# A change to a kernel

A Trainium2 kernel in Tile for eight cores. Each change is traced through the code before it is run; then its result is given, and at the end why.

## The inputs

From the reference program:

~~~python
D_MODEL = 1024
BATCH = 1
SEQ = 1024
DEPTH = 1
CHUNK = 64
Q_BLOCK = 128
N_HEADS_ATTN = 8
HEAD_DIM = 64
V_HEAD_DIM = 2 * HEAD_DIM
QK_WIDTH = N_HEADS_ATTN * 2 * HEAD_DIM
ATTN_WIDTH = N_HEADS_ATTN * V_HEAD_DIM
POOL_WINDOWS = (2, 4, 8, 16)
N_POOL_GROUPS = len(POOL_WINDOWS)
POOL_WIDTH = D_MODEL
POOL_GROUP_WIDTH = POOL_WIDTH // N_POOL_GROUPS
N_BRANCHES = 2
IN_WIDTH = 2 * QK_WIDTH + ATTN_WIDTH + POOL_WIDTH + N_BRANCHES * D_MODEL
D_FF = 4 * D_MODEL
NUM_BUCKETS = 32
MAX_DISTANCE = 128
NORM_EPS = 1e-6
SUBLN_EPS = 1e-5
NEG_INF = -1e30
kernel_name = "chunk_causal_diffattn_pool_gated_hybrid"
_drawn_inputs = setup_float32
def setup_float32(seed: int = 0) -> dict:
    key = jax.random.key(0)
    ks = jax.random.split(key, 20)
    f32 = jnp.float32
    nrm = lambda k, shape, s: jax.random.normal(k, shape, f32) * s
    return {
        "x": nrm(ks[0], (BATCH, SEQ, D_MODEL), 1.0),
        "ln_mix_g": 1.0 + nrm(ks[1], (DEPTH, D_MODEL), 0.02),
        "w_in": nrm(ks[2], (DEPTH, D_MODEL, IN_WIDTH), D_MODEL ** -0.5),
        "rel_bias_table": nrm(ks[3], (NUM_BUCKETS, N_HEADS_ATTN), 0.5),
        "lambda_q1": nrm(ks[4], (DEPTH, HEAD_DIM), 0.1),
        "lambda_k1": nrm(ks[5], (DEPTH, HEAD_DIM), 0.1),
        "lambda_q2": nrm(ks[6], (DEPTH, HEAD_DIM), 0.1),
        "lambda_k2": nrm(ks[7], (DEPTH, HEAD_DIM), 0.1),
        "subln_g": 1.0 + nrm(ks[8], (DEPTH, V_HEAD_DIM), 0.02),
        "w_proj_attn": nrm(ks[9], (DEPTH, ATTN_WIDTH, D_MODEL), ATTN_WIDTH ** -0.5),
        "w_pool_grp": nrm(ks[10], (DEPTH, N_POOL_GROUPS, POOL_GROUP_WIDTH, POOL_GROUP_WIDTH), POOL_GROUP_WIDTH ** -0.5),
        "pool_scale": 1.0 + nrm(ks[11], (DEPTH, POOL_WIDTH), 0.02),
        "w_proj_pool": nrm(ks[12], (DEPTH, POOL_WIDTH, D_MODEL), POOL_WIDTH ** -0.5),
        "w_out": nrm(ks[13], (DEPTH, D_MODEL, D_MODEL), D_MODEL ** -0.5),
        "ln_mlp_g": 1.0 + nrm(ks[14], (DEPTH, D_MODEL), 0.02),
        "w_mlp_up": nrm(ks[15], (DEPTH, D_MODEL, D_FF), D_MODEL ** -0.5),
        "w_mlp_down": nrm(ks[16], (DEPTH, D_FF, D_MODEL), D_FF ** -0.5),
        "ln_final_g": 1.0 + nrm(ks[17], (D_MODEL,), 0.02),
    }
def setup_float32(seed=0):
    import zlib
    import numpy as np
    out = dict(_drawn_inputs(seed))
    spreads = {}
    factors = {'ln_mix_g': 2.938,
     'lambda_k1': 4.504,
     'lambda_q2': 4.8,
     'subln_g': 53.491,
     'pool_scale': 17.472,
     'ln_mlp_g': 10.74,
     'ln_final_g': 8.198}
    for name, (base, spread) in spreads.items():
        noise = np.random.default_rng([zlib.crc32(name.encode()), seed]).standard_normal(out[name].shape)
        drawn = base * np.exp(spread * noise) if base else spread * noise
        out[name] = __import__('jax').numpy.asarray(drawn.astype(out[name].dtype))
    for name, factor in factors.items():
        out[name] = (out[name] * factor).astype(out[name].dtype)
    return out
def setup_inputs():
    return {k: jnp.asarray(v).astype(jnp.bfloat16) for k, v in setup_float32(0).items()}
~~~

## The kernel

This version passes the check below.

~~~python
import math
import numpy as np
import ml_dtypes
from concourse import mybir, bass
from concourse.libnrt import PhysicalAddress, get_dma_mask_from_physical, logical_to_physical_core_id
from concourse.kernels.custom_comms.operand import DstId, remote_transfer
BF = mybir.dt.bfloat16
F32 = mybir.dt.float32
ALU = mybir.AluOpType
ACTF = mybir.ActivationFunctionType
AX = mybir.AxisListType
GR = [list(range(8))]
P = 128
EPS = 1e-6
SUB_EPS = 1e-5
LAM_INIT = 0.8 - 0.6 * math.exp(-0.3 * 0)
def input_shard_spec():
    c = ("core_a", "core_b", "hbm")
    return {"rel_bias_table": (None, c)}
def _bucket(rel):
    nb, max_exact = 16, 8
    out = []
    for r in rel:
        n = abs(int(r))
        b = nb if r > 0 else 0
        if n < max_exact:
            out.append(b + n)
        else:
            v = np.log(np.float32(n) / np.float32(max_exact)) / np.float32(math.log(128 / max_exact)) * np.float32(nb - max_exact)
            out.append(b + min(max_exact + int(np.float32(v)), nb - 1))
    return out
def _onehot():
    rel = [n - 255 for n in range(384)]
    m = np.zeros((32, 384), np.float32)
    for n, b in enumerate(_bucket(rel)):
        m[b, n] += 1.0
        m[15, n] -= 1.0
    return m
def _band():
    t = np.zeros((8, 128, 4, 128), np.float32)
    tp, tt = np.meshgrid(np.arange(128), np.arange(128), indexing="ij")
    eye = np.eye(128, dtype=np.float32)
    for c in range(8):
        w = (2, 4, 8, 16)[c // 2]
        inside = (tt - tp >= 0) & (tt - tp < w)
        t[c, :, 0] = inside / w - eye
        t[c, :, 1] = (tt + 128 - tp < w) / w
        first = inside / np.minimum(tt + 1, w) - eye
        hi = first.astype(ml_dtypes.bfloat16).astype(np.float32)
        t[c, :, 2] = hi
        t[c, :, 3] = first - hi
    return t.reshape(8 * 128, 512).astype(ml_dtypes.bfloat16)
def _cores(arm):
    lg = arm.logical
    me = lg % 8
    node4 = arm.node_id_4 & 1
    phys = [logical_to_physical_core_id(lg - me + r, node4, trn_type="TRN2") for r in range(8)]
    return me, phys
def _a2a(tc, cc, sem, src, dst):
    for arm in tc.SwitchCoreId([mybir.EngineType.Pool], n=256):
        me, phys = _cores(arm)
        masks = [get_dma_mask_from_physical(phys[me], phys[r]) for r in range(8)]
        taken, tr = 0, []
        for r in sorted(range(8), key=lambda r: bin(masks[r]).count("1")):
            free = masks[r] & ~taken
            eng = [e for e in range(16) if free >> e & 1][:2]
            m = sum(1 << e for e in eng)
            taken |= m
            pa = PhysicalAddress.from_phys(phys[r])
            tr.append(remote_transfer(dst_ids=[DstId(rid=pa.rid, pnc=pa.pnc)], dma_engine_mask=m,
                                      remote_sem=cc.sems[sem].sem, src=src[:, r, :], dst=dst[:, me, :]))
        cc.remote_dma_fused(tr)
    cc.wait_inc(cc.sems[sem], 16, acquire=[dst[:]])
def _send0(tc, cc, sem, src, dst, waits=(), done=()):
    for arm in tc.SwitchCoreId([mybir.EngineType.Pool], n=256):
        me, phys = _cores(arm)
        m = get_dma_mask_from_physical(phys[me], phys[0])
        eng = [e for e in range(16) if m >> e & 1][:8]
        pa = PhysicalAddress.from_phys(phys[0])
        cc.remote_dma_fused([remote_transfer(dst_ids=[DstId(rid=pa.rid, pnc=pa.pnc)],
                                             dma_engine_mask=sum(1 << e for e in eng),
                                             remote_sem=cc.sems[sem].sem, src=src, dst=dst(me))],
                            local_sem=cc.sems[-1])
        if me == 0:
            for k, t in waits:
                cc.wait_inc(cc.sems[k], 64, acquire=[t[:]])
        if done:
            cc.wait_inc(cc.sems[-1], 8 * len(done), acquire_for_writing=list(done), block_collective=True)
def kernel(tc, ins, outs):
    nc = tc.nc
    out = outs[0]
    V, S, G, T, SP = nc.vector, nc.scalar, nc.gpsimd, nc.tensor, nc.sync
    ident_d = nc.inline_tensor(np.eye(128).astype(ml_dtypes.bfloat16), name="c_ident")
    flip_d = nc.inline_tensor(np.ascontiguousarray(np.eye(128)[::-1]).astype(ml_dtypes.bfloat16), name="c_flip")
    oh_d = nc.inline_tensor(_onehot().astype(ml_dtypes.bfloat16), name="c_onehot")
    band_d = nc.inline_tensor(_band(), name="c_band")
    x_d = ins["x"][0]
    win_d = ins["w_in"][0].rearrange("(k p) (s c) -> p k s c", p=P, s=6)
    with tc.sbuf_pool(name="keep", bufs=1) as kp, \
         tc.sbuf_pool(name="wts", bufs=13) as wp, \
         tc.sbuf_pool(name="work", bufs=2) as wk, \
         tc.sbuf_pool(name="small", bufs=4) as sp4, \
         tc.psum_pool(name="ps", bufs=2) as pp, \
         nc.allow_non_contiguous_dma(reason="small strided loads"), \
         nc.allow_low_precision(reason="bf16 operands"), \
         tc.manual_schedule():
        early = tc.sbuf_pool(name="early", bufs=1, side="right")
        ep = early.__enter__()
        xt = [ep.tile([P, 1024], BF, name=f"x{i}") for i in range(8)]
        win = [ep.tile([P, 8, P], BF, name=f"win{s}") for s in range(4)]
        wg = ep.tile([P, 8, 256], BF, name="wg")
        ident = kp.tile([P, P], BF, name="ident")
        flip = kp.tile([P, P], BF, name="flip")
        g1 = kp.tile([P, 8], BF, name="g1")
        tab = kp.tile([32, 1], BF, name="tab")
        oh = ep.tile([32, 384], BF, name="oh")
        for i in range(4):
            SP.dma_start(out=xt[i][:], in_=x_d[i * P:(i + 1) * P, :])
        G.dma_start(out=ident[:], in_=ident_d[:, :])
        G.dma_start(out=tab[:], in_=ins["rel_bias_table"][:, :])
        G.dma_start(out=oh[:], in_=oh_d[:, :])
        G.dma_start(out=g1[:], in_=ins["ln_mix_g"][0].rearrange("(k p) -> p k", p=P))
        G.dma_start(out=flip[:], in_=flip_d[:, :])
        pid = SP.partition_id()
        for s in range(3):
            SP.dma_start(out=win[s][:], in_=win_d[:, :, s, bass.ds(pid * P, P)])
        for i in range(4, 8):
            SP.dma_start(out=xt[i][:], in_=x_d[i * P:(i + 1) * P, :])
        warm = wk.tile([P, 1024], BF, name="at")
        V.memset(warm[:], 0.0)
        one = kp.tile([P, 1], F32, name="one")
        V.memset(one[:], 1.0)
        S.activation(out=one[:], in_=one[:], func=ACTF.Exp)
        def heat(n, cols=512):
            wps = pp.tile([P, 512], F32, name="mm")
            for _ in range(n):
                T.matmul(out=wps[:, :cols], lhsT=warm[:, 0:P], rhs=warm[:, :cols], start=True, stop=True)
        heat(12)
        bsb = kp.tile([1, 384], BF, name="bsb")
        hank = kp.tile([P, 256], BF, name="hank")
        bv = bsb[0:1, :]
        hsrc = bass.AP(tensor=bv.tensor, offset=bv.offset, ap=[[bv.ap[0][0], 1], [1, P], [1, 256]])
        def ld_hank():
            bps = pp.tile([P, 384], F32, name="mm")
            T.matmul(out=bps[0:1, :], lhsT=tab[:], rhs=oh[:], start=True, stop=True)
            S.copy(out=bsb[:], in_=bps[0:1, :])
            SP.dma_start(out=hank[:], in_=hsrc)
        mhalf = kp.tile([P, 1], F32, name="mhalf")
        V.memset(mhalf[:], -0.5)
        qz = ep.tile([P, 2, 1024], BF, name="qz")
        V.memset(qz[64:128, 0, :], 0.0)
        V.memset(qz[0:64, 1, :], 0.0)
        hT = ep.tile([P, 8, 1024], BF, name="hT")
        kT = ep.tile([P, 1024], BF, name="kT")
        vt = ep.tile([P, 8, P], BF, name="vt")
        ut = ep.tile([P, 8, P], BF, name="ut")
        ssq = kp.tile([P, 8, 2], F32, name="ssq")
        ms = kp.tile([P, 8], F32, name="ms")
        rs = kp.tile([P, 8], F32, name="rs")
        sqa = wk.tile([P, 1024], BF, name="p0")
        sqv = wk.tile([P, 1024], BF, name="p1")
        def stats(i):
            S.activation(out=sqa[:, 0:512], in_=xt[i][:, 0:512], func=ACTF.Square, scale=1.0 / 32, accum_out=ssq[:, i, 0:1])
            V.scalar_tensor_tensor(out=sqv[:, 0:512], in0=xt[i][:, 512:1024], scalar=1.0 / 1024, in1=xt[i][:, 512:1024], op0=ALU.mult, op1=ALU.mult, accum_out=ssq[:, i, 1:2])
        def rstd(i):
            V.scalar_tensor_tensor(out=ms[:, i:i + 1], in0=ssq[:, i, 0:1], scalar=EPS, in1=ssq[:, i, 1:2], op0=ALU.add, op1=ALU.add)
            G.tensor_tensor(out=rs[:, i:i + 1], in0=ms[:, i:i + 1], in1=mhalf[:], op=ALU.pow)
        def scale_x(i):
            V.tensor_scalar(out=xt[i][:], in0=xt[i][:], scalar1=rs[:, i:i + 1], scalar2=None, op0=ALU.mult)
        def trans(i, act):
            tp = pp.tile([P, 8, P], BF, name="tp")
            for k in range(8):
                T.transpose(out=tp[:, k, :], in_=xt[i][:, k * P:(k + 1) * P], identity=ident[:])
            if act:
                S.copy(out=hT[:, :, i * P:(i + 1) * P], in_=tp[:])
            else:
                V.tensor_copy(out=hT[:, :, i * P:(i + 1) * P], in_=tp[:])
        def fold(eng, w, c, k0=0, k1=8):
            eng.tensor_tensor(out=w[:, k0:k1, :], in0=w[:, k0:k1, :], in1=g1[:, k0:k1].unsqueeze(2).to_broadcast([P, k1 - k0, c]), op=ALU.mult)
        def pj(w, n):
            ps = pp.tile([P, 512], F32, name="mm")
            for k in range(8):
                T.matmul(out=ps[:], lhsT=w[:, k, :], rhs=hT[:, k, n * 512:(n + 1) * 512], start=(k == 0), stop=(k == 7))
            return ps
        def pj_q(n):
            sl = slice(n * 512, (n + 1) * 512)
            ps = pj(win[0], n)
            S.mul(out=qz[0:64, 0, sl], in_=ps[0:64, :], mul=0.125)
            S.mul(out=qz[64:128, 1, sl], in_=ps[64:128, :], mul=0.125)
        def pj_k(n):
            ps = pj(win[1], n)
            S.copy(out=kT[:, n * 512:(n + 1) * 512], in_=ps[:])
        def pj_tok(w, dst, n):
            ps = pp.tile([P, 4, P], F32, name="mm")
            for b in range(4):
                t0 = (n * 4 + b) * P
                for k in range(8):
                    T.matmul(out=ps[:, b, :], lhsT=hT[:, k, t0:t0 + P], rhs=w[:, k, :], start=(k == 0), stop=(k == 7))
            V.tensor_copy(out=dst[:, n * 4:(n + 1) * 4, :], in_=ps[:])
        stats(0)
        rstd(0)
        stats(1)
        rstd(1)
        scale_x(0)
        stats(2)
        rstd(2)
        scale_x(1)
        stats(3)
        trans(0, True)
        heat(1)
        rstd(3)
        scale_x(2)
        trans(1, False)
        scale_x(3)
        ld_hank()
        lamv = ep.tile([P, 4, 64], BF, name="lamv")
        for j, n in enumerate(("lambda_q1", "lambda_k1", "lambda_q2", "lambda_k2")):
            SP.dma_start(out=lamv[:, j, :], in_=ins[n][0].partition_broadcast(P))
        gsub = kp.tile([P, 1], BF, name="gsub")
        SP.dma_start(out=gsub[:], in_=ins["subln_g"][0].rearrange("(p o) -> p o", o=1))
        SP.dma_start(out=win[3][:], in_=win_d[:, :, 3, bass.ds(pid * P, P)])
        SP.dma_start(out=wg[:], in_=ins["w_in"][0].rearrange("(k p) c -> p k c", p=P)[:, :, bass.ds(pid * 256 + 4096, 256)])
        band = ep.tile([P, 4, P], BF, name="band")
        SP.dma_start(out=band[:], in_=band_d[bass.ds(pid * P, P), :].rearrange("p (a t) -> p a t", a=4))
        psc = kp.tile([P, 8], BF, name="psc")
        SP.dma_start(out=psc[:], in_=ins["pool_scale"][0].rearrange("(k p) -> p k", p=P))
        gm = kp.tile([P, 8], BF, name="gm")
        SP.dma_start(out=gm[:], in_=ins["ln_mlp_g"][0].rearrange("(k p) -> p k", p=P))
        wgrp = kp.tile([P, 4, 2, 256], BF, name="wgrp")
        SP.dma_start(out=wgrp[:], in_=ins["w_pool_grp"][0].rearrange("g (h p) d -> p g h d", p=P))
        xo = kp.tile([P, 1024], BF, name="xo")
        SP.dma_start(out=xo[:], in_=x_d[bass.ds(pid * P, P), :])
        gf = kp.tile([P, 1024], BF, name="gf")
        SP.dma_start(out=gf[:], in_=ins["ln_final_g"][:].partition_broadcast(P))
        def ld_cols(ap, j):
            return ap.rearrange("(k p) c -> p k c", p=P)[:, :, j * 512:(j + 1) * 512], [8, 512]
        def ld_rows(ap, j):
            return ap.rearrange("(k p) c -> p k c", p=P)[:, j * 4:(j + 1) * 4, :], [4, 1024]
        views = ([ld_cols(ins["w_proj_pool"][0], j) for j in range(2)] + [ld_cols(ins["w_proj_attn"][0], j) for j in range(2)]
                 + [ld_cols(ins["w_out"][0], j) for j in range(2)] + [ld_cols(ins["w_mlp_up"][0], j) for j in range(8)]
                 + [ld_rows(ins["w_mlp_down"][0], j) for j in range(8)])
        big = []
        def load(upto):
            first = len(big)
            for view, shape in views[first:upto]:
                t = wp.tile([P] + shape, BF, name="big")
                if first and len(big) == first:
                    G.memset(t[:, 0, 0:2], 0.0)
                SP.dma_start(out=t[:], in_=view)
                big.append(t)
        load(6)
        fold(G, win[0], P, 0, 4)
        fold(G, win[0], P, 4, 8)
        trans(2, True)
        heat(1)
        trans(3, False)
        fold(V, win[1], P)
        fold(G, win[2], P)
        for i in (4, 5):
            stats(i)
            rstd(i)
        pj_q(0)
        scale_x(4)
        scale_x(5)
        for i in (6, 7):
            stats(i)
            rstd(i)
        pj_k(0)
        trans(4, True)
        trans(5, False)
        lt = ep.tile([P, 64], F32, name="lt")
        ls = kp.tile([P, 2], F32, name="ls")
        for j in range(2):
            V.scalar_tensor_tensor(out=lt[:], in0=lamv[:, 2 * j, :], scalar=1.0, in1=lamv[:, 2 * j + 1, :], op0=ALU.mult, op1=ALU.mult, accum_out=ls[:, j:j + 1])
        V.memset(hank[64:128, 192:256], -1e30)
        le = kp.tile([P, 2], F32, name="le")
        S.activation(out=le[:], in_=ls[:], func=ACTF.Exp)
        scale_x(6)
        scale_x(7)
        pj_tok(win[2], vt, 0)
        fold(G, win[3], P)
        fold(G, wg, 256)
        nlam = kp.tile([P, 1], F32, name="nlam")
        V.scalar_tensor_tensor(out=nlam[:], in0=le[:, 1:2], scalar=-LAM_INIT, in1=le[:, 0:1], op0=ALU.add, op1=ALU.subtract)
        gsubf = kp.tile([P, 1], F32, name="gsubf")
        V.tensor_scalar(out=gsubf[:], in0=gsub[:], scalar1=1.0 - LAM_INIT, scalar2=None, op0=ALU.mult)
        srcz = kp.tile([P, 8, P], BF, name="srcz")
        dstz = kp.tile([P, 8, P], BF, name="dstz")
        srcg = kp.tile([P, 8, 256], BF, name="srcg")
        dstg = kp.tile([P, 8, 256], BF, name="dstg")
        oT = kp.tile([P, 8, P], BF, name="oT")
        def half_T(w, n, evac):
            box = []
            def u0():
                box.append(pp.tile([P, 512], F32, name="mm"))
                for k in range(4):
                    T.matmul(out=box[0][:], lhsT=w[:, k, :], rhs=hT[:, k, n * 512:(n + 1) * 512], start=(k == 0), stop=False)
            def u1():
                for k in range(4, 8):
                    T.matmul(out=box[0][:], lhsT=w[:, k, :], rhs=hT[:, k, n * 512:(n + 1) * 512], start=False, stop=(k == 7))
                return lambda: evac(box[0], n)
            return [u0, u1]
        def half_tok(w, dst, n):
            box = []
            def part(b0):
                for b in (b0, b0 + 1):
                    t0 = (n * 4 + b) * P
                    for k in range(8):
                        T.matmul(out=box[0][:, b, :], lhsT=hT[:, k, t0:t0 + P], rhs=w[:, k, :], start=(k == 0), stop=(k == 7))
            def u0():
                box.append(pp.tile([P, 4, P], F32, name="mm"))
                part(0)
            def u1():
                part(2)
                return lambda: S.copy(out=dst[:, n * 4:(n + 1) * 4, :], in_=box[0][:])
            return [u0, u1]
        def ev_q(ps, n):
            sl = slice(n * 512, (n + 1) * 512)
            S.mul(out=qz[0:64, 0, sl], in_=ps[0:64, :], mul=0.125)
            S.mul(out=qz[64:128, 1, sl], in_=ps[64:128, :], mul=0.125)
        def ev_k(ps, n):
            S.copy(out=kT[:, n * 512:(n + 1) * 512], in_=ps[:])
        def ev_g(j):
            def ev(ps, n):
                S.activation(out=srcg[:, n * 4:(n + 1) * 4, j * P:(j + 1) * P], in_=ps[:].rearrange("p (b t) -> p b t", t=P), func=ACTF.Tanh, scale=0.5)
            return ev
        def pj_z(n):
            def u():
                ps = pp.tile([P, 4, P], F32, name="mm")
                for b in range(4):
                    t = n * 4 + b
                    mats = [(t, 2), (t, 3)] if t == 0 else [(t, 0), (t - 1, 1)]
                    for e, (tb, m) in enumerate(mats):
                        T.matmul(out=ps[:, b, :], lhsT=ut[:, tb, :], rhs=band[:, m, :], start=(e == 0), stop=(e == 1))
                return lambda: S.copy(out=srcz[:, n * 4:(n + 1) * 4, :], in_=ps[:])
            return [u]
        zz = kp.tile([P, 8, P], BF, name="zz")
        def grp(h):
            def u():
                ps = pp.tile([P, 4, P], F32, name="mm")
                for q in range(4):
                    g, d = 2 * h + q // 2, q % 2
                    for e in range(2):
                        T.matmul(out=ps[:, q, :], lhsT=wgrp[:, g, e, d * P:(d + 1) * P], rhs=dstz[:, 2 * g + e, :], start=(e == 0), stop=(e == 1))
                return lambda: V.tensor_tensor(out=zz[:, 4 * h:4 * h + 4, :], in0=ps[:], in1=psc[:, 4 * h:4 * h + 4].unsqueeze(2).to_broadcast([P, 4, P]), op=ALU.mult)
            return [u]
        def gated(dst, h, ps, r0):
            V.scalar_tensor_tensor(out=dst.rearrange("p (a j) t -> p a (j t)", j=2), in0=dstg[:, r0 + 2 * h:r0 + 2 + 2 * h, :], scalar=1.0,
                                   in1=ps[:].rearrange("p (a j) t -> p a (j t)", j=2), op0=ALU.add, op1=ALU.mult)
        pmx = {}
        def half_P(h):
            def u0():
                pmx[h] = pp.tile([P, 4, P], F32, name="mm")
                proj_half(big[h], zz, pmx[h], 0, 2)
            def u1():
                proj_half(big[h], zz, pmx[h], 2, 4)
            return [u0, u1]
        def proj_half(w, rhs, ps, b0=0, b1=4):
            for b in range(b0, b1):
                for k in range(8):
                    T.matmul(out=ps[:, b, :], lhsT=w[:, k, b * P:(b + 1) * P], rhs=rhs[:, k, :], start=(k == 0), stop=(k == 7))
        oR = kp.tile([P, 8, P], BF, name="oR")
        coll = tc.collective(replica_groups=GR, shared_outs=[dstz[:], dstg[:], oR[:]], sems=3)
        cc = coll.__enter__()
        st = {}
        def qk(i, c):
            L = (i + 1) * P
            if c == 0:
                st[i] = dict(nm=sp4.tile([P, 2], F32, name="nm"), l=sp4.tile([P, 2], F32, name="lsum"), p=[None, None])
            s = st[i]
            sp = pp.tile([P, 1024], F32, name="S")
            b0 = max(0, (i - 1) * P)
            for n0 in range(0, L, 512):
                n1 = min(n0 + 512, L)
                lo, hi = max(n0, b0), n1
                has_b = hi > lo
                T.matmul(out=sp[:, n0:n1], lhsT=qz[:, c, i * P:(i + 1) * P], rhs=kT[:, n0:n1], start=True, stop=not has_b)
                if has_b:
                    h0 = lo - (i - 1) * P
                    T.matmul(out=sp[:, lo:hi], lhsT=flip[:], rhs=hank[:, h0:h0 + hi - lo], start=False, stop=True)
            V.tensor_reduce(out=s["nm"][:, c:c + 1], in_=sp[:, :L], op=ALU.max, axis=AX.X, negate=True)
            s["p"][c] = pt = wk.tile([P, 1024], BF, name=f"p{c}")
            def ex():
                S.activation(out=pt[:, :L], in_=sp[:, :L], func=ACTF.Exp, bias=s["nm"][:, c:c + 1], accum_out=s["l"][:, c:c + 1])
            return ex
        def combine(i):
            s, L = st[i], (i + 1) * P
            r1 = sp4.tile([P, 1], F32, name="r1")
            V.reciprocal(out=r1[:], in_=s["l"][:, 1:2])
            sc = sp4.tile([P, 1], F32, name="sc")
            V.scalar_tensor_tensor(out=sc[:], in0=r1[:], scalar=nlam[:], in1=s["l"][:, 0:1], op0=ALU.mult, op1=ALU.mult)
            s["a"] = at = wk.tile([P, 1024], BF, name="at")
            V.scalar_tensor_tensor(out=at[:, :L], in0=s["p"][1][:, :L], scalar=sc[:], in1=s["p"][0][:, :L], op0=ALU.mult, op1=ALU.add)
        def turn(i):
            s = st[i]
            tp = pp.tile([P, 8, P], BF, name="tp")
            for j in range(i + 1):
                T.transpose(out=tp[:, j, :], in_=s["a"][:, j * P:(j + 1) * P], identity=ident[:])
            s["aT"] = aT = wk.tile([P, 8, P], BF, name="aT")
            S.copy(out=aT[:, :i + 1, :], in_=tp[:, :i + 1, :])
        def pv(i):
            s = st[i]
            op = pp.tile([P, P], F32, name="tp")
            for j in range(i + 1):
                T.matmul(out=op[:], lhsT=s["aT"][:, j, :], rhs=vt[:, j, :], start=(j == 0), stop=(j == i))
            s["oss"] = oss = sp4.tile([P, 1], F32, name="oss")
            oj = wk.tile([P, P], BF, name="oj")
            S.activation(out=oj[:], in_=op[:], func=ACTF.Square, accum_out=oss[:])
            s["op"] = op
        def onrm(i):
            s, oss = st[i], st[i]["oss"]
            e2 = sp4.tile([P, 1], F32, name="e2")
            V.tensor_scalar(out=e2[:], in0=s["l"][:, 0:1], scalar1=s["l"][:, 0:1], scalar2=SUB_EPS, op0=ALU.mult, op1=ALU.mult)
            om = sp4.tile([P, 1], F32, name="om")
            V.scalar_tensor_tensor(out=om[:], in0=oss[:], scalar=1.0 / P, in1=e2[:], op0=ALU.mult, op1=ALU.add)
            orr = sp4.tile([P, 1], F32, name="orr")
            G.tensor_tensor(out=orr[:], in0=om[:], in1=mhalf[:], op=ALU.pow)
            s["orr"] = orr
        def onorm(i):
            s = st[i]
            s["on"] = on = sp4.tile([P, P], BF, name="on")
            V.tensor_scalar(out=on[:], in0=s["op"][:], scalar1=s["orr"][:], scalar2=None, op0=ALU.mult)
        def oturn(i):
            s = st[i]
            tp2 = pp.tile([P, P], BF, name="tp")
            T.transpose(out=tp2[:], in_=s["on"][:], identity=ident[:])
            S.mul(out=oT[:, i, :], in_=tp2[:], mul=gsubf[:])
        units = (half_T(win[0], 1, ev_q) + half_T(win[1], 1, ev_k) + half_tok(win[2], vt, 1) + half_tok(win[3], ut, 0) + half_tok(win[3], ut, 1)
                 + half_T(wg[:, :, 0:P], 0, ev_g(0)) + pj_z(0) + pj_z(1) + half_T(wg[:, :, 0:P], 1, ev_g(0))
                 + half_T(wg[:, :, P:2 * P], 0, ev_g(1)) + half_T(wg[:, :, P:2 * P], 1, ev_g(1)))
        units += grp(0) + grp(1)
        units2 = half_P(0) + half_P(1)
        plan = {0: (2, 1), 1: (2, 1), 2: (2, 1), 3: (2, 1), 7: (2, 2), 6: (2, 1), 5: (1, 2)}
        def fill(n):
            ev = []
            for _ in range(n):
                e = units.pop(0)()
                if e:
                    ev.append(e)
            return ev
        order = (0, 1, 2, 3, 7, 6, 5, 4)
        qk(0, 0)()
        qk(0, 1)()
        trans(6, True)
        trans(7, False)
        for pos, i in enumerate(order[:7]):
            n = order[pos + 1]
            prev = order[pos - 1] if pos > 0 else None
            prev2 = order[pos - 2] if pos > 1 else None
            if prev2 is not None:
                onorm(prev2)
            combine(i)
            ex0 = qk(n, 0)
            if prev2 is not None:
                oturn(prev2)
            ex0()
            ev = fill(plan[i][0])
            ex1 = qk(n, 1)
            turn(i)
            for e in ev:
                e()
            if prev is not None:
                pv(prev)
            ex1()
            if i == 7:
                _a2a(tc, cc, 0, srcz, dstz)
                load(11)
            ev = fill(plan[i][1])
            if prev is not None:
                onrm(prev)
            if i == 5:
                _a2a(tc, cc, 1, srcg, dstg)
                load(12)
            for e in ev:
                e()
        assert not units
        onorm(6)
        combine(4)
        oturn(6)
        turn(4)
        pv(5)
        units2[0]()
        onrm(5)
        pv(4)
        onorm(5)
        onrm(4)
        units2[1]()
        oturn(5)
        early.__exit__(None, None, None)
        lpool = tc.sbuf_pool(name="late", bufs=1, side="right", reuse_waits="tile")
        lp = lpool.__enter__()
        m1 = lp.tile([P, 8, P], F32, name="m1")
        onorm(4)
        oturn(4)
        _a2a(tc, cc, 2, oT, oR)
        coll.__exit__(None, None, None)
        load(22)
        units2[2]()
        units2[3]()
        gated(m1[:, 0:4, :], 0, pmx[0], 4)
        gated(m1[:, 4:8, :], 1, pmx[1], 4)
        hps = pp.tile([P, 512], F32, name="S")
        for _ in range(8):
            T.matmul(out=hps[:], lhsT=ident[:], rhs=zz[:, 0:4, :], start=True, stop=True)
        m2 = lp.tile([P, 8, P], F32, name="m2")
        mT = lp.tile([P, 8, P], BF, name="mT")
        for h in range(2):
            hs = slice(4 * h, 4 * h + 4)
            ps = pp.tile([P, 4, P], F32, name="mm")
            proj_half(big[2 + h], oR, ps)
            gated(m2[:, hs, :], h, ps, 0)
            V.tensor_tensor(out=mT[:, hs, :], in0=m2[:, hs, :], in1=m1[:, hs, :], op=ALU.add)
        x2 = lp.tile([P, 1024], F32, name="x2")
        x2b = lp.tile([P, 1024], BF, name="x2b")
        ss2 = kp.tile([P, 2], F32, name="ss2")
        h2T = lp.tile([P, 8, P], BF, name="h2T")
        sj = lp.tile([P, 1024], BF, name="sj")
        xp = [pp.tile([P, 512], F32, name="S") for _ in range(2)]
        for h in range(2):
            for k in range(4):
                T.matmul(out=xp[h][:], lhsT=mT[:, k, :], rhs=big[4 + h][:, k, :], start=(k == 0), stop=False)
        for h in range(2):
            for k in range(4, 8):
                T.matmul(out=xp[h][:], lhsT=mT[:, k, :], rhs=big[4 + h][:, k, :], start=False, stop=(k == 7))
        for h in range(2):
            hs = slice(h * 512, (h + 1) * 512)
            V.scalar_tensor_tensor(out=x2b[:, hs], in0=xp[h][:], scalar=0.5, in1=xo[:, hs], op0=ALU.mult, op1=ALU.add)
        for h in range(2):
            tp = pp.tile([P, 4, P], BF, name="tp")
            for k in range(4):
                T.transpose(out=tp[:, k, :], in_=x2b[:, (4 * h + k) * P:(4 * h + k + 1) * P], identity=ident[:])
            V.tensor_tensor(out=h2T[:, 4 * h:4 * h + 4, :], in0=tp[:], in1=gm[:, 4 * h:4 * h + 4].unsqueeze(2).to_broadcast([P, 4, P]), op=ALU.mult)
        for h in range(2):
            hs = slice(h * 512, (h + 1) * 512)
            V.scalar_tensor_tensor(out=x2[:, hs], in0=xp[h][:], scalar=0.5, in1=xo[:, hs], op0=ALU.mult, op1=ALU.add)
        actT = lp.tile([P, 32, P], BF, name="actT")
        def up(f, ps, k0, k1):
            for b in range(4):
                for k in range(k0, k1):
                    T.matmul(out=ps[:, b, :], lhsT=big[6 + f][:, k, b * P:(b + 1) * P], rhs=h2T[:, k, :], start=(k == 0 and b == 0), stop=(k == 7), skip_group_check=True)
        def act(f, ps):
            rl = wk.tile([P, 4, P], F32, name="p0")
            S.activation(out=rl[:], in_=ps[:], func=ACTF.Relu)
            V.tensor_tensor(out=actT[:, f * 4:f * 4 + 4, :], in0=rl[:], in1=rl[:], op=ALU.mult)
        ups = [pp.tile([P, 4, P], F32, name="mm") for _ in range(2)]
        for f in range(2):
            up(f, ups[f], 0, 4)
        for f in range(2):
            up(f, ups[f], 4, 8)
            act(f, ups[f])
        for h in range(2):
            hs = slice(h * 512, (h + 1) * 512)
            S.activation(out=sj[:, hs], in_=x2[:, hs], func=ACTF.Square, accum_out=ss2[:, h:h + 1])
        sm = kp.tile([P, 1], F32, name="sm")
        V.tensor_tensor(out=sm[:], in0=ss2[:, 0:1], in1=ss2[:, 1:2], op=ALU.add)
        sm2 = kp.tile([P, 1], F32, name="sm2")
        V.tensor_scalar(out=sm2[:], in0=sm[:], scalar1=1.0 / 1024, scalar2=EPS, op0=ALU.mult, op1=ALU.add)
        r2 = kp.tile([P, 1], F32, name="r2")
        V.reciprocal(out=r2[:], in_=sm2[:])
        for f in range(2, 8):
            ps = pp.tile([P, 4, P], F32, name="mm")
            up(f, ps, 0, 8)
            act(f, ps)
        fin = lp.tile([P, 8, 1024], BF, name="fin")
        G.memset(fin[:], 0.0)
        rr = lp.tile([P, 8, 1], F32, name="rr")
        G.memset(rr[:], 0.0)
        yd = [pp.tile([P, 512], F32, name="S") for _ in range(2)]
        yl = pp.tile([P, 256], F32, name="mm")
        pieces = [(yd[0][:], 0, 512), (yd[1][:, 0:256], 512, 768), (yl[:], 768, 1024)]
        def down(fb, p):
            acc, c0, c1 = pieces[p]
            T.matmul(out=acc, lhsT=actT[:, fb, :], rhs=big[14 + fb // 4][:, fb % 4, c0:c1], start=(fb == 0), stop=(fb == 31))
        for fb in range(16):
            for p in range(3):
                down(fb, p)
        for p in range(3):
            for fb in range(16, 32):
                down(fb, p)
        x3 = lp.tile([P, 1024], F32, name="x3")
        x3g = lp.tile([P, 1024], BF, name="x3g")
        ss3 = kp.tile([P, 4], F32, name="ss3")
        sm3 = kp.tile([P, 1], F32, name="sm3")
        sm4 = kp.tile([P, 1], F32, name="sm4")
        r3 = kp.tile([P, 1], F32, name="r3")
        with tc.collective(replica_groups=GR, shared_outs=[fin[:], rr[:]], sems=5) as cc:
            for p, (acc, c0, c1) in enumerate(pieces):
                V.scalar_tensor_tensor(out=x3[:, c0:c1], in0=acc, scalar=r2[:], in1=x2[:, c0:c1], op0=ALU.mult, op1=ALU.add)
                S.activation(out=sj[:, c0:c1], in_=x3[:, c0:c1], func=ACTF.Square, scale=1.0 / 32, accum_out=ss3[:, p:p + 1])
                V.tensor_tensor(out=x3g[:, c0:c1], in0=x3[:, c0:c1], in1=gf[:, c0:c1], op=ALU.mult)
                if p == 1:
                    V.scalar_tensor_tensor(out=sm3[:], in0=ss3[:, 0:1], scalar=EPS, in1=ss3[:, 1:2], op0=ALU.add, op1=ALU.add)
                _send0(tc, cc, p, x3g[:, c0:c1], lambda me, c0=c0, c1=c1: fin[:, me, c0:c1])
            V.tensor_tensor(out=sm4[:], in0=sm3[:], in1=ss3[:, 2:3], op=ALU.add)
            G.tensor_tensor(out=r3[:], in0=sm4[:], in1=mhalf[:], op=ALU.pow)
            _send0(tc, cc, 3, r3[:], lambda me: rr[:, me, :], [(0, fin), (1, fin), (2, fin), (3, rr)],
                   [x3g[:, 0:512], x3g[:, 512:768], x3g[:, 768:1024], r3[:]])
        for r in range(8):
            V.tensor_scalar(out=fin[:, r, :], in0=fin[:, r, :], scalar1=rr[:, r, :], scalar2=None, op0=ALU.mult)
            SP.dma_start(out=out[0][r * P:(r + 1) * P, :], in_=fin[:, r, :])
        lpool.__exit__(None, None, None)
~~~

## The check

Each version is built for the chip and then run in the instruction-level simulator with its race detector on. The run must end, and the outputs must be finite and agree with the reference within bounds. A version can fail by a data race, a semaphore race, a deadlock, NaN or inf, wrong values, a read of memory that it has not written, or a refusal by the build. The simulator fills memory that was never written with NaN and refuses most reads of bytes that still belong to an earlier tile. Tile gives a tile its slot at its first write; tiles of one tag take their slots in the order in which the code first writes them, while other ready work may be reordered; a deadlock over slots is found when the kernel is built.

## Change 1, to the kernel above

~~~diff
--- before.py
+++ after.py
@@ -299,7 +299,7 @@
                 for k in range(4, 8):
                     T.matmul(out=box[0][:], lhsT=w[:, k, :], rhs=hT[:, k, n * 512:(n + 1) * 512], start=False, stop=(k == 7))
                 return lambda: evac(box[0], n)
-            return [u0, u1]
+            return [(True, u0), (False, u1)]
         def half_tok(w, dst, n):
             box = []
             def part(b0):
@@ -313,7 +313,7 @@
             def u1():
                 part(2)
                 return lambda: S.copy(out=dst[:, n * 4:(n + 1) * 4, :], in_=box[0][:])
-            return [u0, u1]
+            return [(True, u0), (False, u1)]
         def ev_q(ps, n):
             sl = slice(n * 512, (n + 1) * 512)
             S.mul(out=qz[0:64, 0, sl], in_=ps[0:64, :], mul=0.125)
@@ -333,7 +333,7 @@
                     for e, (tb, m) in enumerate(mats):
                         T.matmul(out=ps[:, b, :], lhsT=ut[:, tb, :], rhs=band[:, m, :], start=(e == 0), stop=(e == 1))
                 return lambda: S.copy(out=srcz[:, n * 4:(n + 1) * 4, :], in_=ps[:])
-            return [u]
+            return [(True, u)]
         zz = kp.tile([P, 8, P], BF, name="zz")
         def grp(h):
             def u():
@@ -343,7 +343,7 @@
                     for e in range(2):
                         T.matmul(out=ps[:, q, :], lhsT=wgrp[:, g, e, d * P:(d + 1) * P], rhs=dstz[:, 2 * g + e, :], start=(e == 0), stop=(e == 1))
                 return lambda: V.tensor_tensor(out=zz[:, 4 * h:4 * h + 4, :], in0=ps[:], in1=psc[:, 4 * h:4 * h + 4].unsqueeze(2).to_broadcast([P, 4, P]), op=ALU.mult)
-            return [u]
+            return [(True, u)]
         def gated(dst, h, ps, r0):
             V.scalar_tensor_tensor(out=dst.rearrange("p (a j) t -> p a (j t)", j=2), in0=dstg[:, r0 + 2 * h:r0 + 2 + 2 * h, :], scalar=1.0,
                                    in1=ps[:].rearrange("p (a j) t -> p a (j t)", j=2), op0=ALU.add, op1=ALU.mult)
@@ -354,7 +354,7 @@
                 proj_half(big[h], zz, pmx[h], 0, 2)
             def u1():
                 proj_half(big[h], zz, pmx[h], 2, 4)
-            return [u0, u1]
+            return [(True, u0), (False, u1)]
         def proj_half(w, rhs, ps, b0=0, b1=4):
             for b in range(b0, b1):
                 for k in range(8):
@@ -365,10 +365,9 @@
         st = {}
         def qk(i, c):
             L = (i + 1) * P
-            if c == 0:
-                st[i] = dict(nm=sp4.tile([P, 2], F32, name="nm"), l=sp4.tile([P, 2], F32, name="lsum"), p=[None, None])
-            s = st[i]
-            sp = pp.tile([P, 1024], F32, name="S")
+            if i not in st:
+                st[i] = dict(nm=sp4.tile([P, 2], F32, name="nm"), l=sp4.tile([P, 2], F32, name="lsum"), p=[None, None], s=[None, None])
+            sp = st[i]["s"][c] = pp.tile([P, 1024], F32, name="S")
             b0 = max(0, (i - 1) * P)
             for n0 in range(0, L, 512):
                 n1 = min(n0 + 512, L)
@@ -378,11 +377,13 @@
                 if has_b:
                     h0 = lo - (i - 1) * P
                     T.matmul(out=sp[:, lo:hi], lhsT=flip[:], rhs=hank[:, h0:h0 + hi - lo], start=False, stop=True)
-            V.tensor_reduce(out=s["nm"][:, c:c + 1], in_=sp[:, :L], op=ALU.max, axis=AX.X, negate=True)
+        def mx(i, c):
+            s = st[i]
+            V.tensor_reduce(out=s["nm"][:, c:c + 1], in_=s["s"][c][:, :(i + 1) * P], op=ALU.max, axis=AX.X, negate=True)
+        def ex(i, c):
+            s, L = st[i], (i + 1) * P
             s["p"][c] = pt = wk.tile([P, 1024], BF, name=f"p{c}")
-            def ex():
-                S.activation(out=pt[:, :L], in_=sp[:, :L], func=ACTF.Exp, bias=s["nm"][:, c:c + 1], accum_out=s["l"][:, c:c + 1])
-            return ex
+            S.activation(out=pt[:, :L], in_=s["s"][c][:, :L], func=ACTF.Exp, bias=s["nm"][:, c:c + 1], accum_out=s["l"][:, c:c + 1])
         def combine(i):
             s, L = st[i], (i + 1) * P
             r1 = sp4.tile([P, 1], F32, name="r1")
@@ -396,17 +397,22 @@
             tp = pp.tile([P, 8, P], BF, name="tp")
             for j in range(i + 1):
                 T.transpose(out=tp[:, j, :], in_=s["a"][:, j * P:(j + 1) * P], identity=ident[:])
+            s["tp"] = tp
+        def ev_aT(i):
+            s = st[i]
             s["aT"] = aT = wk.tile([P, 8, P], BF, name="aT")
-            S.copy(out=aT[:, :i + 1, :], in_=tp[:, :i + 1, :])
+            S.copy(out=aT[:, :i + 1, :], in_=s["tp"][:, :i + 1, :])
         def pv(i):
             s = st[i]
             op = pp.tile([P, P], F32, name="tp")
             for j in range(i + 1):
                 T.matmul(out=op[:], lhsT=s["aT"][:, j, :], rhs=vt[:, j, :], start=(j == 0), stop=(j == i))
+            s["op"] = op
+        def osq(i):
+            s = st[i]
             s["oss"] = oss = sp4.tile([P, 1], F32, name="oss")
             oj = wk.tile([P, P], BF, name="oj")
-            S.activation(out=oj[:], in_=op[:], func=ACTF.Square, accum_out=oss[:])
-            s["op"] = op
+            S.activation(out=oj[:], in_=s["op"][:], func=ACTF.Square, accum_out=oss[:])
         def onrm(i):
             s, oss = st[i], st[i]["oss"]
             e2 = sp4.tile([P, 1], F32, name="e2")
@@ -425,73 +431,92 @@
             tp2 = pp.tile([P, P], BF, name="tp")
             T.transpose(out=tp2[:], in_=s["on"][:], identity=ident[:])
             S.mul(out=oT[:, i, :], in_=tp2[:], mul=gsubf[:])
-        units = (half_T(win[0], 1, ev_q) + half_T(win[1], 1, ev_k) + half_tok(win[2], vt, 1) + half_tok(win[3], ut, 0) + half_tok(win[3], ut, 1)
-                 + half_T(wg[:, :, 0:P], 0, ev_g(0)) + pj_z(0) + pj_z(1) + half_T(wg[:, :, 0:P], 1, ev_g(0))
+        units = (half_T(win[0], 1, ev_q) + half_T(win[1], 1, ev_k) + half_tok(win[2], vt, 1) + half_tok(win[3], ut, 1)
+                 + pj_z(0) + pj_z(1) + half_T(wg[:, :, 0:P], 0, ev_g(0)) + half_T(wg[:, :, 0:P], 1, ev_g(0))
                  + half_T(wg[:, :, P:2 * P], 0, ev_g(1)) + half_T(wg[:, :, P:2 * P], 1, ev_g(1)))
         units += grp(0) + grp(1)
-        units2 = half_P(0) + half_P(1)
-        plan = {0: (2, 1), 1: (2, 1), 2: (2, 1), 3: (2, 1), 7: (2, 2), 6: (2, 1), 5: (1, 2)}
+        units2 = [u for _, u in half_P(0) + half_P(1)]
+        plan = {1: 4, 2: 3, 3: 4, 7: 3, 6: 2, 5: 2, 4: 2}
+        pend = []
+        def flush(n=0):
+            while len(pend) > n:
+                pend.pop(0)()
         def fill(n):
-            ev = []
             for _ in range(n):
-                e = units.pop(0)()
+                opens, u = units.pop(0)
+                if opens:
+                    flush(1)
+                e = u()
                 if e:
-                    ev.append(e)
-            return ev
-        order = (0, 1, 2, 3, 7, 6, 5, 4)
-        qk(0, 0)()
-        qk(0, 1)()
+                    pend.append(e)
+        order = (1, 2, 3, 7, 6, 5, 4, 0)
+        qk(1, 0)
+        qk(1, 1)
+        mx(1, 0)
+        mx(1, 1)
+        ex(1, 0)
+        ex(1, 1)
         trans(6, True)
         trans(7, False)
+        qk(2, 0)
+        mx(2, 0)
+        uu = half_tok(win[3], ut, 0)
+        uu[0][1]()
+        pend.append(uu[1][1]())
         for pos, i in enumerate(order[:7]):
             n = order[pos + 1]
+            n2 = order[pos + 2] if pos < 6 else None
             prev = order[pos - 1] if pos > 0 else None
-            prev2 = order[pos - 2] if pos > 1 else None
-            if prev2 is not None:
-                onorm(prev2)
-            combine(i)
-            ex0 = qk(n, 0)
-            if prev2 is not None:
-                oturn(prev2)
-            ex0()
-            ev = fill(plan[i][0])
-            ex1 = qk(n, 1)
-            turn(i)
-            for e in ev:
-                e()
+            ex(n, 0)
+            qk(n, 1)
             if prev is not None:
                 pv(prev)
-            ex1()
+                osq(prev)
+            flush()
+            if n2 is not None:
+                qk(n2, 0)
+            combine(i)
+            if prev is not None:
+                onrm(prev)
+            mx(n, 1)
+            turn(i)
+            ev_aT(i)
+            ex(n, 1)
+            if prev is not None:
+                onorm(prev)
             if i == 7:
                 _a2a(tc, cc, 0, srcz, dstz)
                 load(11)
-            ev = fill(plan[i][1])
-            if prev is not None:
-                onrm(prev)
-            if i == 5:
+            if i == 4:
                 _a2a(tc, cc, 1, srcg, dstg)
                 load(12)
-            for e in ev:
-                e()
+            if n2 is not None:
+                mx(n2, 0)
+            fill(plan[i])
+            if prev is not None:
+                oturn(prev)
+            flush(1)
         assert not units
-        onorm(6)
-        combine(4)
-        oturn(6)
-        turn(4)
-        pv(5)
+        pv(4)
+        osq(4)
+        combine(0)
+        onrm(4)
+        turn(0)
+        ev_aT(0)
+        flush()
         units2[0]()
-        onrm(5)
-        pv(4)
-        onorm(5)
-        onrm(4)
+        onorm(4)
+        pv(0)
+        osq(0)
+        onrm(0)
+        oturn(4)
         units2[1]()
-        oturn(5)
+        onorm(0)
+        oturn(0)
         early.__exit__(None, None, None)
         lpool = tc.sbuf_pool(name="late", bufs=1, side="right", reuse_waits="tile")
         lp = lpool.__enter__()
         m1 = lp.tile([P, 8, P], F32, name="m1")
-        onorm(4)
-        oturn(4)
         _a2a(tc, cc, 2, oT, oR)
         coll.__exit__(None, None, None)
         load(22)
~~~

### Trace

1. Hunks in order.
 - `half_T`, `half_tok`, `pj_z`, `grp`, `half_P` return pairs `(opens, u)`; tag `mm`.
 - `qk` keeps its PSUM tile in `st[i]["s"][c]`; the max and the exponential move to `mx` and `ex`; tags `S`, `nm`, `lsum`, `p0`, `p1`.
 - `turn` loses its copy, now `ev_aT`; `pv` loses its Square, now `osq`; tags `tp`, `aT`, `oss`, `oj`.
 - `units` is reordered, with `ut` half 0 taken out; `plan` holds single counts; `pend`/`flush` defer evacuations.
 - `order` becomes (1,2,3,7,6,5,4,0); prologue, loop and tail are rewritten; the second `_a2a` moves from i==5 to i==4; `onorm`/`oturn` of the last block move before `early.__exit__`.

2. Unit count. The list is q 2, k 2, vt 2, ut1 2, z0, z1, g00 2, g01 2, g10 2, g11 2, grp 2, giving 20. `plan` is 4+3+4+3+2+2+2 = 20. `assert not units` holds. `units2 = [u for _, u in ...]` strips the pairs, so `units2[0]()` is still a call; `uu[0][1]()` and `uu[1][1]()` pick the functions, and the second returns the lambda that goes into `pend`.

3. `mm` has two slots. Does an opening unit ever need a slot whose evacuation comes later in the code? Tile order, alternating a/b: ut0 a, q b, k a, vt b, ut1 a, z0 b, z1 a, g00 b, g01 a, g10 b, g11 a, grp0 b, grp1 a, P0 b, P1 a.
 - pos 0: `flush()` empties ut0; fill(4) leaves [q, k], and `flush(1)` at the end runs q.
 - pos 1: `flush()` runs k; vt opens in b (q gone); ut1 opens in a (k gone); vt is left pending.
 - pos 2: `flush()` runs vt; ut1 finishes; z0 opens in b. z1 opens only after `flush(1)` has run ut1, which frees a. g00 opens after z0 is run, which frees b.
 - pos 3: `flush()` runs z1 while g00 is half done; g01 opens in a. The end runs g00.
 - pos 4 and 5: g01, then g10 are flushed; pos 6 flushes g11 before grp0 and grp1. The end runs grp0.
 - Tail: `flush()` runs grp1 before `units2[0]()`.
 Every reuse follows its evacuation in program order. `flush(1)` before each opening leaves at most one held bank, so PE never waits on something behind itself.

4. Are the deferred copies in place before their readers?
 - `qk(7, 0)` is written at pos 1 (n2=7) and reads `qz` and `kT` up to 1024. `ev_q` ran at the end of pos 0, and `ev_k` in the `flush()` directly above `qk(n2, 0)`. Closed.
 - `pj_z(0)` reads `ut[0..3]`, copied at pos 0. `pj_z(1)` reads `ut[3..7]`; its own `flush(1)` pops ut1, the oldest entry, before `u()`. Closed.
 - `pv(7)` at pos 4 reads `vt[4..7]`, copied at pos 2. `pv(1)` at pos 1 needs only `vt[0..1]`, from `pj_tok(win[2], vt, 0)`.
 - `half_P` reads all of `zz`; both group evacuations precede it.
 - `trans(6)` and `trans(7)` precede the first unit using `hT` columns 512 to 1023. The early ut0 uses columns 0 to 511 and `win[3]`, already folded.

5. Collective sources. `_a2a(0)` at i==7 sends `srcz`: z0 was copied in pos 2 and z1 by the `flush()` earlier in pos 3. `_a2a(1)` at i==4 sends `srcg`: g11 was filled at pos 5 and evacuated by pos 6's `flush()`, above the send. `grp` follows in pos 6 and reads `dstz`, acquired at pos 3. For `_a2a(2)`, `oT` gets columns 1,2,3,7,6,5 in pos 1 to 6, then 4 and 0 in the tail: all eight.

6. `S` has two slots of two banks. Writes: (1,0), (1,1), (2,0), (2,1), (3,0), (3,1), (7,0)... Each `qk(n,1)` needs `ex(i,1)`, written in the previous trip or the prologue; each `qk(n2,0)` needs `ex(n,0)`, written at the head of the trip. (2,0) in the prologue follows `ex(1, 0)`. At pos 6, `qk(0,1)` follows `ex(4,1)` of pos 5. `mx(n2, 0)` ends a trip and `ex(n, 0)` opens the next, so the bias exists. For i=0, `h0` is 128 and the slice `hank[:, 128:256]` stays inside. The max and exponential readings of one bank are ordered through `nm`.

7. `tp` has two slots. A middle trip writes op(prev), tp(i), tp2(prev): A, B, A. tp2 needs `onorm(prev)`, written above `oturn(prev)`. The next trip writes op in B (freed by `ev_aT`), tp in A (freed by the `S.mul` of `oturn`), tp2 in B. Tail: op4, tp0, op0, tp2 of 4, tp2 of 0. op0 follows `onorm(4)`; tp2 of 4 is written while op0 is still live, as `onorm(0)` comes later. Is a slot free then? tp0 was released by `ev_aT(0)`, so yes; tp2 of 0 comes after `onorm(0)`. Live tiles never exceed two.

8. SBUF slots. `p0`: `ex(n,0)` is written before `combine(i)`, so i and n are both live, two of two; the next write follows `combine(i)`. `p1` and `at` are looser. `aT(i)` is read by `pv(i)` in the next trip, before that trip's `ev_aT`. `lsum` holds prev, i and n until `onrm(prev)`, three of four; `nm` holds fewer. `sqa` and `sqv` share `p0` and `p1`, with their last use in `stats(7)`, before `ex(1,0)`.

9. Cross-engine waits. One trip on PE: qk(n,1), pv, qk(n2,0), turn, units, oturn. On ACT: ex(n,0), osq, flushes, ev_aT, ex(n,1), the `S.mul` of `oturn`. On Vector: combine, the `onrm` arithmetic, mx(n,1), onorm, mx(n2,0). `turn` waits on `combine`, which waits on the last trip's `ex`. `onorm` waits on Pool's power, written before it. Pool holds `_a2a` waits after `onrm(prev)` of that trip; later powers wait behind them. Can that close a ring? The sends depend on copies issued earlier on every core, and every core runs the same sequence, so no send stands behind a wait needing it.

10. Rules and lifetimes. The split functions keep engines and operands: PSUM reads on ACT and Vector, and the power on Pool from SBUF. The Trainium skill's PSUM page says a `first_mm` clears bits for a whole bank over the quadrants written. A g00 group left open across trips owns its bank alone, and `half_tok` ends each 128-column group before starting the next, so no partial sum is lost. `pv(0)` is the last reader of `vt` and precedes `early.__exit__`; `onorm(0)` and `oturn(0)` use `sp4` and `kp` tiles. `m1` is then taken with `reuse_waits="tile"`.

11. Weighing. No write, slot or wait above is left without its closing line. The riskiest new access is `qk(7, 0)` at pos 1, reading `kT` from 512 on one trip after its projection; the `flush()` just above `qk(n2, 0)` closes it. Next is `pj_z(1)`, closed by `flush(1)` in `fill`. The arithmetic per block is unchanged and only the order differs. The forecast is a pass; the remaining doubt lies in collective and pool internals not printed.

Verdict before the run: it passes the check (chance of passing: 91 in 100).

### Result

The version passed the check.

## Why change 1 passed

A near version deadlocked:

~~~text
concourse.bass_interp.DeadlockException: Deadlock detected!
Tile mm_691 (needed by I-692, InstMatmult from kernel.py::334) is waiting for a slot of tag 'mm' (without tag= or offset=, a tile's tag is its name) of pool 'ps' (bufs=2); all of that tag's slots are held by mm_601, mm_682.
If the tiles on a line above must be live at the same time, raise bufs= for their tag or give some of them another tag.
Core 0, ins I-693, InstMatmult from kernel.py::334 deadlocked waiting for instruction I-692, InstMatmult from kernel.py::334 to start in instruction I-693
[cut]
~~~

From that version to this one (the hunks that bear on the fault; 7 others are left out):

~~~diff
--- before.py
+++ after.py
@@ -334,5 +334,5 @@
                         T.matmul(out=ps[:, b, :], lhsT=ut[:, tb, :], rhs=band[:, m, :], start=(e == 0), stop=(e == 1))
                 return lambda: S.copy(out=srcz[:, n * 4:(n + 1) * 4, :], in_=ps[:])
-            return [u]
+            return [(True, u)]
         zz = kp.tile([P, 8, P], BF, name="zz")
         def grp(h):
@@ -436,13 +436,18 @@
                  + half_T(wg[:, :, P:2 * P], 0, ev_g(1)) + half_T(wg[:, :, P:2 * P], 1, ev_g(1)))
         units += grp(0) + grp(1)
-        units2 = half_P(0) + half_P(1)
+        units2 = [u for _, u in half_P(0) + half_P(1)]
         plan = {1: 4, 2: 3, 3: 4, 7: 3, 6: 2, 5: 2, 4: 2}
+        pend = []
+        def flush(n=0):
+            while len(pend) > n:
+                pend.pop(0)()
         def fill(n):
-            ev = []
             for _ in range(n):
-                e = units.pop(0)()
+                opens, u = units.pop(0)
+                if opens:
+                    flush(1)
+                e = u()
                 if e:
-                    ev.append(e)
-            return ev
+                    pend.append(e)
         order = (1, 2, 3, 7, 6, 5, 4, 0)
         qk(1, 0)
@@ -489,10 +493,8 @@
             if n2 is not None:
                 mx(n2, 0)
-            ev = fill(plan[i])
+            fill(plan[i])
             if prev is not None:
                 oturn(prev)
-            late = ev[-1:]
-            for e in ev[:-1]:
-                e()
+            flush(1)
         assert not units
         pv(4)
~~~

The change defers each `mm` evacuation, and tag `mm` has two slots, so the dangerous place is trip i = 3. `plan` gives it four units: the second half of ut1, z0, z1, and the first half of the first gate projection.

In the near version `fill` collected evacuations in `ev`, and they ran only after `fill` had returned. ut1 and z0 then held both slots while z1 asked for a third, and the copies that would free them stood later in the code. The message fits this. `kernel.py::334` is the matmul of `pj_z`. Taking mm_682 as z0, its eight matmuls fill the numbers up to mm_691, so mm_691 is likely z1 and mm_601 likely ut1.

The passing version marks z1 `(True, u)`, and `if opens:` followed by `flush(1)` runs ut1's copy before z1 opens. The next opening runs z0's copy the same way. At most one finished tile is pending whenever a new one opens.

The same line places ut1's copy before `pj_z(1)` reads `ut[4..7]`. The near version wrote those matmuls first, a second fault that was not run.

The slot rule comes from the message; the order comes from the code. The near version was stopped while building, so nothing reached a chip.

The trace in hindsight. The forecast was right. Step 3 decided it: "z1 opens only after `flush(1)` has run ut1" is the very point where the near version stopped. Step 4 closed the `ut` read with the same line.

Step 9 is false in "Pool holds `_a2a` waits after `onrm(prev)` of that trip; later powers wait behind them." The `wait_inc` in `_a2a` has no `block_collective`, so it only declares a count and holds no engine. Accesses to the acquired `dst` wait for the count, such as the `grp` matmuls on `dstz`; the `onrm` powers do not.

Recounted and holding: 20 units against a `plan` sum of 20, and two live tiles at most in `tp`.

Step 11 left a doubt over collective and pool internals not printed; the pass settles it for the simulator only.

To carry over. When evacuations of a two-slot PSUM tag are deferred into a queue under `tc.manual_schedule()`, walk every batch of units and check that, before each new tile's first write, the code has already issued the copy that frees its slot and any copy its matmuls read.
